# A change to a kernel

A Trainium2 kernel in raw Bass. Each change is traced through the code before it is run; then its result is given, and at the end why.

## The inputs

From the reference program:

~~~python
D_MODEL = 2048
BATCH = 1
SEQ = 256
DEPTH = 1
BRANCH_W = D_MODEL // 2
N_BRANCH = 3
RW_HEAD = 64
RW_HEADS = BRANCH_W // RW_HEAD
RW_DECAY_RANK = 64
RW_AAA_RANK = 64
RW_LN_EPS = 64e-5
RW_COLS = 4 * BRANCH_W + RW_DECAY_RANK + RW_AAA_RANK
SSD_HEAD = 64
SSD_HEADS = BRANCH_W // SSD_HEAD
SSD_GROUPS = 4
SSD_STATE = 128
SSD_CONV = 4
SSD_CHUNK = 128
SSD_XBC = BRANCH_W + 2 * SSD_GROUPS * SSD_STATE
SSD_COLS = BRANCH_W + SSD_XBC + SSD_HEADS
SSD_NORM_EPS = 1e-5
SC_CONV = 3
SC_COLS = 4 * BRANCH_W
GATE_COLS = N_BRANCH * D_MODEL
IN_COLS = RW_COLS + SSD_COLS + SC_COLS + GATE_COLS
NORM_EPS = 1e-6
kernel_name = "hybrid_rwkv7_mamba2_shortconv_gated_merge"
_drawn_inputs = setup_inputs
def setup_inputs(seed: int = 0) -> dict:
    key = jax.random.key(seed)
    ks = jax.random.split(key, 24)
    f32 = jnp.float32
    nrm = lambda k, shape, s: jax.random.normal(k, shape, f32) * s
    dt0 = jnp.exp(jax.random.uniform(ks[14], (DEPTH, SSD_HEADS), f32) * (np.log(0.1) - np.log(0.001)) + np.log(0.001))
    return {
        'x': nrm(ks[0], (BATCH, SEQ, D_MODEL), 1.0),
        'norm_w': 1.0 + nrm(ks[1], (DEPTH, D_MODEL), 0.05),
        'w_in': nrm(ks[2], (DEPTH, D_MODEL, IN_COLS), D_MODEL ** -0.5),
        'rw_mu': jax.random.uniform(ks[3], (DEPTH, RW_COLS), f32),
        'rw_w0': jax.random.uniform(ks[4], (DEPTH, BRANCH_W), f32, -6.0, 1.0),
        'rw_w2': nrm(ks[5], (DEPTH, RW_DECAY_RANK, BRANCH_W), 0.5 * RW_DECAY_RANK ** -0.5),
        'rw_a0': nrm(ks[6], (DEPTH, BRANCH_W), 0.5),
        'rw_a2': nrm(ks[7], (DEPTH, RW_AAA_RANK, BRANCH_W), 0.5 * RW_AAA_RANK ** -0.5),
        'rw_kk': 0.85 + nrm(ks[8], (DEPTH, BRANCH_W), 0.05),
        'rw_ka': 1.0 + nrm(ks[9], (DEPTH, BRANCH_W), 0.05),
        'rw_rk': nrm(ks[10], (DEPTH, RW_HEADS, RW_HEAD), 0.1),
        'rw_ln_w': 1.0 + nrm(ks[11], (DEPTH, BRANCH_W), 0.05),
        'rw_ln_b': nrm(ks[12], (DEPTH, BRANCH_W), 0.01),
        'ssd_conv_w': nrm(ks[13], (DEPTH, SSD_CONV, SSD_XBC), SSD_CONV ** -0.5),
        'ssd_conv_b': nrm(ks[15], (DEPTH, SSD_XBC), 0.01),
        'ssd_dt_bias': dt0 + jnp.log(-jnp.expm1(-dt0)),
        'ssd_a_log': jnp.log(jax.random.uniform(ks[16], (DEPTH, SSD_HEADS), f32, 1.0, 16.0)),
        'ssd_d': 1.0 + nrm(ks[17], (DEPTH, SSD_HEADS), 0.1),
        'ssd_norm_w': 1.0 + nrm(ks[18], (DEPTH, BRANCH_W), 0.05),
        'sc_conv_w': nrm(ks[19], (DEPTH, SC_CONV, BRANCH_W), SC_CONV ** -0.5),
        'w_branch': nrm(ks[20], (DEPTH, N_BRANCH, BRANCH_W, D_MODEL), BRANCH_W ** -0.5),
        'w_out': nrm(ks[21], (DEPTH, D_MODEL, D_MODEL), D_MODEL ** -0.5),
        'final_norm_w': 1.0 + nrm(ks[22], (D_MODEL,), 0.05),
    }
def setup_inputs(seed=0):
    import zlib
    import numpy as np
    out = dict(_drawn_inputs(seed))
    spreads = {}
    factors = {'rw_w2': 8.0,
     'rw_kk': 28.144,
     'rw_ka': 4.437,
     'rw_ln_w': 5.436,
     'rw_ln_b': 41.175,
     'ssd_conv_b': 8.0,
     'ssd_d': 2.846,
     'ssd_norm_w': 3.939}
    for name, (base, spread) in spreads.items():
        noise = np.random.default_rng([zlib.crc32(name.encode()), seed]).standard_normal(out[name].shape)
        drawn = base * np.exp(spread * noise) if base else spread * noise
        out[name] = __import__('jax').numpy.asarray(drawn.astype(out[name].dtype))
    for name, factor in factors.items():
        out[name] = (out[name] * factor).astype(out[name].dtype)
    return out
~~~

## The kernel

This version passes the check below. Parts that the changes do not touch are left out, as marked.

~~~python
from contextlib import ExitStack
import numpy as np
import concourse.bass as bass
from concourse import mybir
F32 = mybir.dt.float32
F32R = mybir.dt.float32r
ALU = mybir.AluOpType
ACT = mybir.ActivationFunctionType
AX = mybir.AxisListType
P = 128
D = 2048
T = 256
W = 1024
KT = D // P
CT = W // P
# ... lines 16 to 29 left out
CL = 64
NC = T // CL
CPB = P // CL
# ... lines 33 to 38 left out
ITER = 20
LAST = 12
# ... lines 41 to 47 left out
LAST_TILES = 6
MAIN_TILES = PRE_TILES + 7 * ITER_TILES + LAST_TILES
SLOTS = 2 * ITER
# ... lines 51 to 59 stand in the diff
    ctx = ExitStack()
    with ctx:
        def sb(name, shape, dt=F32):
            return ctx.enter_context(nc.sbuf_tensor(name, shape, dt))
# ... lines 64 to 72 left out
        ohi = sb("ohi", [P, CT, T], F32R)
        olo = sb("olo", [P, CT, T], F32R)
# ... lines 75 to 78 left out
        kdbd = work[:, 0:1024].rearrange("p (b w c n) -> p b w c n", b=2, w=2, c=CPB)
        uw = work[:, 1024:1536].rearrange("p (q n) -> p q n", q=4)
        yy = work[:, 1536:2048]
        s4 = work[:, 2048:4096].rearrange("p (q n) -> p q n", q=4)
        bc = work[:, 0:2048].rearrange("p (j t) -> p j t", j=8)
        lots = sb("lots", [P, 44, T])
        def lot(a, n=1):
            return lots[:, a, :] if n == 1 else lots[:, a:a + n, :]
        def flat(a, n):
            return lots[:, a:a + n, :].rearrange("p a t -> p (a t)")
        sh = lot(0, 4)
        gg = lot(4, 2)
# ... lines 91 to 97 left out
        ksq, nrm, rin, bon = (lot(n) for n in range(13, 17))
        lshift = lot(15)
        prow = lot(16).rearrange("p (a c) -> p a c", a=2)
        kr = flat(17, 2).rearrange("p (b w t) -> p b w t", b=2, w=2)
        tanhs = lot(19, 2)
        xs2, xst = lot(19), lot(20).rearrange("p (b n) -> p b n", b=2)
        sga, ls, lp = lot(21, 2), lot(23), lot(24)
        seg = flat(21, 3).rearrange("p (e n) -> p e n", e=2)
        vt = lot(25).rearrange("p (b n) -> p b n", b=2)
        xx = flat(26, 2)
        xx4 = xx.rearrange("p (b a n) -> p b a n", b=2, a=4)
# ... lines 109 to 115 stand in the diff
        knrm, krin = lot(11), lot(10)
        cv, cvt = lot(40), lot(41)
        yo, s2g = lot(30), lot(31)
# ... lines 119 to 125 left out
        scb = lot(35, 4)
        scc, scy, scf = lot(39), lot(40), lot(41)
        zp = lot(42, 2)
        sqs = lot(0, 8)
# ... lines 130 to 135 left out
        dskh = sb("dskh", [P, CT])
        ident = sb("ident", [P, P])
        mask4 = sb("mask4", [P, 4, P])
        m16s = sb("m16s", [P, P])
        m16b = lot(13)[:, 0:P]
# ... lines 141 to 146 stand in the diff
        lorat = sb("lorat", [P, 2, P])
        lr = sb("lr", [P, T])
        rowst = sb("rowst", [P, 24])
# ... lines 150 to 155 left out
        st = sb("st", [P, 2, NC, 64])
# ... lines 157 to 164 left out
        ps = ctx.enter_context(nc.psum_tensor("ps", [P, 8, 512], F32))
        A, B, C, E = (ps[:, n, :] for n in range(4, 8))
# ... lines 167 to 181 left out
        names = """f_sum z_ok kdbd_z const_z const_b const_m const_o prm_t prm_ok prm_d x_sq x_rt x_rs x_n x_tr h_hi h_lo ranks_sh lr_ok
            bc_s bc_th bc_ok sc_mm scm_ok dt_v dt_e dt_l dt_ae acs_ok
            dt_tr dat_ok shifted lora_mm tanh_wa sig_wa cum cum_prev exps kk_ok kk_sq kk_mm kk_max kk_rt kk_rin
# ... lines 185 to 191 stand in the diff
        block = ctx.enter_context(nc.Block())
        @block.sync
        def _(sp):
# ... lines 195 to 211 left out
            def load_lora(j):
                sp.dma_start(lorat[0:64, 0, :], rw_w2[0, :, bass.ds(j * P, P)]).then_inc(lora_in, 16)
                sp.dma_start(lorat[64:128, 1, :], rw_a2[0, :, bass.ds(j * P, P)]).then_inc(lora_in, 16)
# ... lines 215 to 283 left out
        def _(pool):
# ... lines 285 to 327 left out
                gp.tensor_tensor(scx[:, 2:2 + T], scb[:, 1, :], scb[:, 2, :], ALU.mult).then_inc(s["sc_cx"], 1)
                pool.wait_ge(s["yc_ok"], j + 1)
                gp.tensor_tensor(ysq, yc, yc, ALU.mult).then_inc(s["ysq_ok"], 1)
# ... lines 331 to 342 left out
            for j in range(CT):
                last = gp.tensor_tensor(sqs[:, j, :], o[:, 1, j, :], o[:, 1, j, :], ALU.mult)
            last.then_inc(s["sq_ok"], 1)
        @block.scalar
        def _(act):
# ... lines 348 to 392 left out
            def half_logits(j):
                act.wait_ge(s["lora_mm"], j + 1)
                sc.activation(tanhs[:, 0, :], A[:, 0:T], ACT.Tanh, scale=0.5, bias=halfb[:, bass.ds(j, 1)])
                sc.activation(tanhs[:, 1, :], C[:, 0:T], ACT.Tanh, scale=0.5,
                              bias=halfb[:, bass.ds(j + CT, 1)]).then_inc(s["tanh_wa"], 1)
            for c in range(PRE):
# ... lines 399 to 407 left out
                if c == 26:
                    act.wait_ge(s["dt_tr"], 1)
                    sc.activation(dat[:].rearrange("p w b h -> p (w b h)"), E[:, 0:64], ACT.Copy).then_inc(s["dat_ok"], 1)
                if c == 4:
                    act.wait_ge(s["const_m"], 1)
                    proj(0, 0, 2, pq[:, 0, 1:1 + T])
                    sc.activation(qq[:, 0, :], ps[:, 2, 0:T], ACT.Copy, scale=omm[:, 32:33]).then_inc(tile_out, 1)
# ... lines 415 to 417 left out
                if c % 4 == 0 and 8 <= c <= 20:
                    for t in range(2):
# ... lines 420 to 424 left out
                        sc.activation(cvt, cv, ACT.Tanh, scale=0.5).then_inc(s["bc_th"], 1)
                if c == 24:
                    act.wait_ge(s["ranks_sh"], 1)
                    sc.activation(lr[0:64, :], lshift[0:64, :], ACT.Tanh)
                    sc.activation(lr[64:128, :], lshift[64:128, :], ACT.Copy).then_inc(s["lr_ok"], 1)
# ... lines 430 to 451 left out
            def main(j, last):
                base = PRE + j * ITER
                strip0 = PRE_STRIPS + j * 5
                nchunks = LAST if last else ITER
                def split(c):
                    split_hi(base + c, c % RING, PRE // RING + j * (ITER // RING) + c // RING + 1)
                for t in range(2 * (LAST + GATES) if last else SLOTS):
# ... lines 459 to 473 left out
                    if t == 21:
                        act.wait_ge(s["shifted"], j * 4 + 4)
                        sc.activation(s2g, sh[:, 3, :], ACT.Tanh, scale=0.5).then_inc(s["g_th"], 1)
                    if t == 4:
# ... lines 478 to 480 left out
                        sc.activation(xx4[:, :, 0:4:3, :], cvk[:, :, 1, :].rearrange("p b (e n) -> p b e n", e=2),
                                      ACT.Copy).then_inc(s["vt_ok"], 1)
# ... lines 483 to 488 left out
                        op.then_inc(s["kdbd_ok"], 1)
                    if t == 8:
                        proj(strip0, 0, BANKS[0], xp[:, 3:3 + T]).then_inc(tile_out, 1)
                        proj(strip0, 1, BANKS[0] + 1, zp[:, 0, :])
                        sc.activation(zp[:, 1, :], ps[:, BANKS[0] + 1, 0:T], ACT.Tanh, scale=0.5).then_inc(tile_out, 1)
                    if t == 10:
                        act.wait_ge(s["acb_in"], j * 16 + 16)
                        for e in range(2):
                            for b in range(2):
                                op = sc.activation(seg[:, e, b * T:(b * T + T) if b == 0 else 384],
                                                   acb[:, e, b * P:T], ACT.Relu, scale=-1.0,
                                                   bias=dat[:, 0, b, bass.ds(2 * j + e, 1)])
# ... lines 501 to 510 stand in the diff
                                      scale=0.5).then_inc(s["xst_ok"], 1)
                    if t == 16:
                        proj(strip0 + 1, 0, BANKS[1], scb[:, 0, :]).then_inc(tile_out, 1)
                        proj(strip0 + 1, 1, BANKS[1] + 1, scb[:, 1, :]).then_inc(tile_out, 1)
                    if t == 15:
                        act.wait_ge(s["sol_tr"], j + 1)
                        for q in range(2, 4):
                            act.dma_start(tb[:, q, :, :], sol_2[8 * q:8 * q + 8, :, :, :]).then_inc(s["t_in"], 16)
# ... lines 519 to 524 stand in the diff
                    if t == V_P1 + 4:
                        act.wait_ge(s["yx_mm"], j + 1)
# ... lines 527 to 549 stand in the diff
                        shift_tile(j + 1, 0, t - 31, BANKS[3], strip0 + 3)
                    if t == 35 and not last:
                        kk_root(j + 1)
# ... lines 553 to 556 left out
            def split_merged(i):
                act.wait_ge(s["mt"], i + 1)
                src = ps[:, 4 + 2 * (i % 2):6 + 2 * (i % 2), :].rearrange("p a (k t) -> p (a k) t", k=2)
                sc.activation(hhi[:, 4 * i:4 * i + 4, :], src, ACT.Copy).then_inc(s["m_hi"], 1)
            for n in range(3):
                if n > 0:
                    base = MAIN_END + n * 4 * GATES
                    act.wait_ge(s["gn_ok"] if n == 1 else s["oa_ok"], CT)
                    act.wait_ge(chunk_used, base)
                    for half in range(2):
                        r = slice(4 * half, 4 * half + 4)
                        sc.activation(ohi[:, r, :], o[:, 2 - n, r, :], ACT.Copy).then_inc(s["osp_hi"], 1)
# ... lines 569 to 588 left out
            def outs(i, tail):
# ... lines 590 to 593 left out
                for b in range(2):
                    act.wait_ge(s["out_ok"], i * 2 + (b + 1))
                    sc.activation(sqd[:, b, :], xtok[:, b, bass.ds(i * OW, OW)], ACT.Square,
                                  accum_out=rowst[:, bass.ds(i + (8 + 4 * b), 1)]).then_inc(s["f_sq"], 1)
# ... lines 598 to 605 left out
            sc.activation(z[:, 1, 1024:D], z[:, 1, 1024:D], ACT.Copy, scale=rowst[:, 5:6]).then_inc(s["f_act"], 1)
# ... lines 607 to 609 left out
        def _(dve):
            v = nc.vector
            tt, ts, stt = v.tensor_tensor, v.tensor_scalar, v.scalar_tensor_tensor
            dve.wait_ge(s["const_m"], 1)
            for e in range(2):
                i = slice(64 - 64 * e, 128 - 64 * e)
# ... lines 616 to 621 stand in the diff
            v.reciprocal(rowst[:, 4:6], rowst[:, 2:4]).then_inc(s["x_rs"], 1)
            dve.wait_ge(s["x_rs"], 1)
            for b in range(2):
                ts(rdiag[:, b, :], ident[:], rowst[:, 4 + b:5 + b], None, ALU.mult).then_inc(s["x_n"], 1)
            dve.wait_ge(s["prm_ok"], 1)
            ts(omm[:], prm[:, MU:MU + 33], -1.0, 1.0, ALU.mult, ALU.add)
            ts(halfb[:], prm[:, W0:W0 + 16], 0.5, None, ALU.mult)
            def split_lo(c, slot, width=CW):
                dve.wait_ge(hi_done, c + 1)
                tt(wlo[:, slot, :, 0:width], raw[:, slot, :, 0:width], whi[:, slot, :, 0:width].bitcast(F32),
                   ALU.subtract).then_inc(lo_done, 1)
# ... lines 633 to 643 left out
            for k in range(KT):
                dve.wait_ge(s["h_hi"], k + 1)
                stt(hlo[:, k, :], ps[:, 4 + k % 4, 0:T], prm[:, NW + k:NW + k + 1], hhi[:, k, :].bitcast(F32),
                    ALU.mult, ALU.subtract).then_inc(s["h_lo"], 1)
# ... lines 648 to 650 left out
            ts(dskh[:], dsk[:], 0.5, None, ALU.mult).then_inc(s["prm_d"], 1)
            def shift(j, w):
                dve.wait_ge(tile_out, PRE_TILES + j * ITER_TILES - 3 + ORDER[w])
                stt(sh[:, w, :], pq[:, w, 0:T], prm[:, bass.ds(j + (MU + w * CT), 1)], qq[:, w, :], ALU.mult, ALU.add
                    ).then_inc(s["shifted"], 1)
            def shift_k(j):
                shift(j, 1)
                dve.wait_ge(s["shifted"], j * 4 + 1)
                ts(kk, sh[:, 1, :], prm[:, bass.ds(j + KK, 1)], None, ALU.mult).then_inc(s["kk_ok"], 1)
            def kk_floor(j):
                dve.wait_ge(s["kk_mm"], j + 1)
                ts(ksq, B[:, 0:T], 1e-24, None, ALU.max).then_inc(s["kk_max"], 1)
# ... lines 663 to 665 left out
            def decays(j):
                dve.wait_ge(s["tanh_wa"], j + 1)
                ts(sga, tanhs, 0.5, 0.5, ALU.mult, ALU.add).then_inc(s["sig_wa"], 1)
                dve.wait_ge(s["sig_wa"], j + 1)
                v.tensor_tensor_scan(ls, restart[:], sga[:, 0, :], 0.0, ALU.mult, ALU.add).then_inc(s["cum"], 1)
            for c in range(PRE):
# ... lines 672 to 681 left out
                if c == 4:
# ... lines 683 to 686 left out
                    stt(dts[:, 1, :], dts[:, 0, :], -1.0, dts[:, 0, :], ALU.mult, ALU.max).then_inc(s["dt_v"], 1)
                if c % 4 == 0 and 8 <= c <= 20:
                    for t in range(2):
# ... lines 690 to 693 left out
                        stt(bc[:, m, :], cvt, 1.0, cv, ALU.add, ALU.mult).then_inc(s["bc_ok"], 1)
                        dve.wait_ge(s["bc_ok"], m + 1)
                if c == 24:
                    dve.wait_ge(s["dt_e"], 1)
                    ts(dts[:, 3, :], dts[:, 2, :], 1.0, None, ALU.add).then_inc(s["dt_v"], 1)
                    dve.wait_ge(s["dt_v"], 2)
                    stt(dts[:, 1, :], dts[:, 3, :], -1.0, dts[:, 2, :], ALU.add, ALU.subtract).then_inc(s["dt_v"], 1)
# ... lines 701 to 703 left out
                    tt(dts[:, 2, :], dts[:, 1, :], dts[:, 5, :], ALU.mult).then_inc(s["dt_v"], 1)
                    dve.wait_ge(s["dt_v"], 5)
                    dve.wait_ge(s["dt_l"], 1)
                    tt(dts[:, 1, :], dts[:, 4, :], dts[:, 2, :], ALU.subtract).then_inc(s["dt_v"], 1)
                    dve.wait_ge(s["dt_v"], 6)
                    stt(dts[:, 5, :], dts[:, 0, :], 0.0, dts[:, 1, :], ALU.max, ALU.add).then_inc(s["dt_v"], 1)
                    dve.wait_ge(s["dt_v"], 7)
                    dve.wait_ge(s["dt_ae"], 1)
                    ts(dts[:, 3, :], dts[:, 5, :], dtc[:, 2:3], -1.0, ALU.mult, ALU.mult).then_inc(s["dt_v"], 1)
                    dve.wait_ge(s["dt_v"], 8)
                    v.tensor_tensor_scan(acs[:], ones[0:16, 0:1].broadcast_to([16, T]), dts[:, 3, :], 0.0,
                                         ALU.mult, ALU.add).then_inc(s["acs_ok"], 1)
                    for g in range(NG):
                        dve.wait_ge(s["sc_mm"], g + 1)
                        tt(scm[:, g, :], ps[:, 4 + g, 0:384], causal[:], ALU.mult).then_inc(s["scm_ok"], 1)
# ... lines 719 to 721 left out
            def gated(n, i):
                for b in range(2):
# ... lines 724 to 730 left out
                    if n == 0:
                        tt(m, sgt[:, b, :], ps[:, b, :], ALU.mult).then_inc(s["gy_ok"], 1)
                    else:
                        tt(gy[:, b, :], sgt[:, b, :], ps[:, b, :], ALU.mult).then_inc(s["gy_ok"], 1)
                        dve.wait_ge(s["gy_ok"], g + 1)
                        tt(m, m, gy[:, b, :], ALU.add).then_inc(s["mg_ok"], 1)
            def main(j, last):
                base = PRE + j * ITER
                nt = PRE_TILES + j * ITER_TILES
                nchunks = LAST if last else ITER
                def col(at):
                    return prm[:, bass.ds(j + at, 1)]
                def scores(b):
# ... lines 744 to 748 left out
                    tt(adt[:], ps[:, 4:6, 256:384], m16s[:].unsqueeze(1).broadcast_to([P, 2, P]), ALU.mult
                       ).then_inc(s["adt_ok"], 1)
# ... lines 751 to 753 left out
                    dve.wait_ge(s["adt_ok"], j * 2 + b + 1)
# ... lines 755 to 760 left out
                def solve_step(k):
# ... lines 762 to 767 left out
                    tt(prod, n.unsqueeze(2).broadcast_to([32, 2, k, k]), x, ALU.mult).then_inc(s["sol_p"], 1)
                    dve.wait_ge(s["sol_p"], j * 9 + k)
                    v.tensor_reduce(sol_t8[:, :, 33 * r + 1:33 * r + 1 + k], prod, AX.X, ALU.add).then_inc(s["sol_r"], 1)
                def solve_corner(k):
# ... lines 772 to 776 left out
                    tt(prod, left.unsqueeze(2).broadcast_to([32, 8, 8, 8]),
                       right.rearrange("p i t -> p t i").unsqueeze(1).broadcast_to([32, 8, 8, 8]), ALU.mult
                       ).then_inc(s["sol_p"], 1)
                    dve.wait_ge(s["sol_p"], j * 9 + k)
                    v.tensor_reduce(dst, prod, AX.X, ALU.add).then_inc(s["sol_r"], 1)
                def seg_times(e, b):
                    r = slice(0, T) if b == 0 else slice(T, 384)
                    return stt(seg[:, e, r].unsqueeze(1), seg[:, e, r].unsqueeze(1),
# ... lines 785 to 791 stand in the diff
                    if t == 0:
                        dve.wait_ge(s["kh_ok"], j + 1)
                        ts(k2, sga[:, 1, :], -1.0, col(KA), ALU.add, ALU.mult).then_inc(s["ka_t"], 1)
                        dve.wait_ge(s["ka_t"], j + 1)
                        stt(k2, k2, 1.0, sh[:, 1, :], ALU.add, ALU.mult).then_inc(s["k2_ok"], 1)
                    if t == 1:
                        dve.wait_ge(s["exps"], j + 1)
                        dve.wait_ge(s["k2_ok"], j + 1)
                        tt(kr[:, :, 1, :], sh[:, 0, :].rearrange("p (b t) -> p b t", b=2),
                           gg[:, 0, :].rearrange("p (b t) -> p b t", b=2), ALU.mult)
                        tt(kd, k2, gg[:, 1, :], ALU.mult)
# ... lines 803 to 806 left out
                        stt(bd, bv, -1.0, gg[:, 1, :], ALU.mult, ALU.mult).then_inc(s["prod_ok"], 1)
# ... lines 808 to 811 left out
                    if t == 22:
                        dve.wait_ge(s["shifted"], j * 4 + 4)
                        dve.wait_ge(s["g_th"], j + 1)
                        stt(s2g, s2g, 1.0, sh[:, 3, :], ALU.add, ALU.mult)
# ... lines 816 to 819 left out
                    if t == 17:
                        dve.wait_ge(s["t_in"], j * 64 + 64)
                        tt(tx.rearrange("p q w (h u) -> p (q w) h u", h=2),
                           tb[:].rearrange("p q w u -> p (q w) u").unsqueeze(2).broadcast_to([P, 8, 2, BLK]),
                           par[:].unsqueeze(1).broadcast_to([P, 8, 2, BLK]), ALU.mult).then_inc(s["tx_ok"], 1)
# ... lines 825 to 850 stand in the diff
                    if t == 9:
                        dve.wait_ge(s["n_in"], j * 64 + 64)
                        for k in range(1, 5):
# ... lines 854 to 872 left out
                    if t == 22:
                        dve.wait_ge(s["x_th"], j + 1)
                        stt(xs2, cvt, 1.0, cv, ALU.add, ALU.mult).then_inc(s["xs_ok"], 1)
                    if t == V_P1 + 1:
                        dve.wait_ge(s["rk_mm"], j + 1)
                        tt(bon, E[:, T:2 * T], sh[:, 2, :], ALU.mult).then_inc(s["bon_ok"], 1)
# ... lines 879 to 896 stand in the diff
                                dve.wait_ge(s["sc_s"], j * 3 + k)
                                op = stt(scy, scx[:, k:k + T], col(SCW + k * CT), scy, ALU.mult, ALU.add)
# ... lines 899 to 923 stand in the diff
                        ts(yo, yo, col(LNW), col(LNB), ALU.mult, ALU.add).then_inc(s["ln_v"], 1)
                        dve.wait_ge(s["ln_v"], j * 4 + 3)
                        tt(yo, yo, bon, ALU.add).then_inc(s["ln_v"], 1)
# ... lines 927 to 932 stand in the diff
            with dve.Fori(0, CT - 1) as j:
                main(j, False)
            main(CT - 1, True)
            gated(0, 0)
            def split_merged(i):
                r = slice(4 * i, 4 * i + 4)
                dve.wait_ge(s["m_hi"], i + 1)
                src = ps[:, 4 + 2 * (i % 2):6 + 2 * (i % 2), :].rearrange("p a (k t) -> p (a k) t", k=2)
                tt(hlo[:, r, :], src, hhi[:, r, :].bitcast(F32), ALU.subtract).then_inc(s["m_lo"], 1)
# ... lines 942 to 972 left out
            def outs(i, tail):
# ... lines 974 to 978 left out
                for b in range(2):
# ... lines 980 to 983 left out
                    tt(xtok[:, b, cols], ps[:, OUT_BANK[i] + b, :], xtok[:, b, cols], ALU.add).then_inc(s["out_ok"], 1)
                for b in range(2):
                    dve.wait_ge(s["out_ok"], i * 2 + (b + 1))
                    tt(z[:, b, cols], xtok[:, b, cols], fnw[:, cols], ALU.mult).then_inc(s["z_ok"], 1)
# ... lines 988 to 996 left out
            for b, half in ((0, 0), (0, 1), (1, 0)):
                part = z[:, b, half * 1024:(half + 1) * 1024]
                ts(part, part, rowst[:, 4 + b:5 + b], None, ALU.mult).then_inc(s["f_ok"], 1)
        @block.tensor
        def _(pe):
            mm, tr = nc.tensor.matmul, nc.tensor.transpose
# ... lines 1003 to 1005 left out
            tr(A[:, P:P + ROWS1], prow[0:ROWS1, 1, :], ident[0:ROWS1, 0:ROWS1]).then_inc(s["prm_t"], 1)
# ... lines 1007 to 1032 left out
            def norm_and_logits(j):
                pe.wait_ge(s["kk_sq"], j + 1)
                mm(B[:, 0:T], head1[:], ksq, start=True, stop=True).then_inc(s["kk_mm"], 1)
                pe.wait_ge(lora_in, j * 32 + 32)
                mm(A[:, 0:T], lorat[0:64, 0, :], lr[0:64, :], start=True, stop=True)
                mm(C[:, 0:T], lorat[64:128, 1, :], lr[64:128, :], start=True, stop=True).then_inc(s["lora_mm"], 1)
            x_by_channel(0, 8)
            for c in range(PRE):
# ... lines 1041 to 1049 left out
                if c == 22:
                    for g in range(NG):
# ... lines 1052 to 1054 left out
                        mm(ps[:, 4 + g, T:384], bg[:, P:T], cg[:, P:T], start=True, stop=True).then_inc(s["sc_mm"], 1)
# ... lines 1056 to 1065 left out
            def gate_half(n, i, y, b, first=False):
# ... lines 1067 to 1074 left out
                if y == GATE_Q and first:
                    pe.wait_ge(tile_out, MAIN_TILES)
                    pe.wait_ge(s["oc_ok"], CT)
# ... lines 1078 to 1104 left out
            def main(j, last):
# ... lines 1106 to 1108 left out
                def score(b):
                    for e in range(2):
# ... lines 1111 to 1115 left out
                        mm(dst[:, T:2 * T], bd[r, c], krb, start=True, stop=True).then_inc(s["score_mm"], 1)
                for t in range(2 * (LAST + GATES) if last else SLOTS):
# ... lines 1118 to 1124 left out
                    if t == 33 and not last:
                        pe.wait_ge(s["var_rt"], j + 1)
                        norm_and_logits(j + 1)
                    if t == 3:
                        pe.wait_ge(s["prod_ok"], j + 1)
                        for b in range(2):
                            tr(E[:, b * T:b * T + P], kd[:, b * P:(b + 1) * P], ident[:])
                            op = tr(E[:, b * T + P:b * T + T], bd[:, b * P:(b + 1) * P], ident[:])
                        op.then_inc(s["tr_kb"], 1)
# ... lines 1134 to 1160 stand in the diff
                                op = mm(B[r, 32 * q:32 * q + 32], s4[r, q, 2 * P + 32 * i:2 * P + 32 * i + 32], tx[r, q, 1, :],
                                        start=True, stop=True)
                        op.then_inc(s["p1_mm"], 1)
                    if t == V_P1 + 1:
                        pe.wait_ge(s["p1_ok"], j + 1)
                        for q in range(4):
                            for i in (0, 2, 3, 1):
                                r = slice(32 * i, 32 * i + 32)
                                if q == i == 0:
                                    mm(A[0:64, 0:32], p1[r, 0:2, :].rearrange("p q n -> p (q n)"), tx[r, q, 0, :],
# ... lines 1171 to 1174 left out
                    if t == V_P1 + 2:
                        pe.wait_ge(s["t32_ok"], j + 1)
                        pe.wait_ge(s["xv_ok"], j + 1)
# ... lines 1178 to 1194 left out
                    if t == V_P1 + 4:
                        pe.wait_ge(s["yx_ok"], j + 1)
                        for q in range(4):
                            for c in range(CPB):
# ... lines 1199 to 1202 left out
                                else:
                                    op = mm(B[w, n], t32[w, q, :], yy[w, n], start=False, stop=True, skip_group_check=True)
                        op.then_inc(s["uw_mm"], 1)
                    if t == V_P1 + 5:
                        pe.wait_ge(s["uw_ok"], j + 1)
                        for q in range(4):
                            r = slice(q * P, q * P + P)
                            mm(A[:, r], uw[:, q, :], s4[:, q, 3 * P:4 * P], start=q == 0, stop=False,
                               skip_group_check=True)
                        for q in range(4):
                            b, e = q // 2, q % 2
# ... lines 1214 to 1250 stand in the diff
                        pe.wait_ge(s["xs_ok"], j + 1)
                        pe.wait_ge(s["nm_ok"], j * 2 + 2)
# ... lines 1253 to 1259 stand in the diff
                            h = slice(64 * e, 64 * e + 64)
                            mm(E[h, T:2 * T], xst[:, 0, h], seg[:, e, 0:T], start=True, stop=False, skip_group_check=True)
# ... lines 1262 to 1271 stand in the diff
                main(j, False)
            main(CT - 1, True)
            for n in range(3):
# ... lines 1275 to 1336 left out
~~~

## The check

Each version is built for the chip and then run in the instruction-level simulator with its race detector on. The run must end, and the outputs must be finite and agree with the reference within bounds. A version can fail by a data race, a semaphore race, a deadlock, NaN or inf, wrong values, a read of memory that it has not written, or a refusal by the build. The simulator fills memory that was never written with NaN and refuses most reads of bytes that still belong to an earlier tile.

## Change 1, to the kernel above

~~~diff
--- before.py
+++ after.py
@@ -51,9 +51,9 @@
 AHEAD = 2
 ORDER = (1, 0, 2, 3)
 V_P1 = 17
-V_XT = 25
-V_YB = 27
-V_ST = V_P1 + 7
+V_ST = V_P1 + 6
+V_XT = V_ST + 1
+V_VAR = V_ST + NC
 def build_program(nc, x, norm_w, w_in, rw_mu, rw_w0, rw_w2, rw_a0, rw_a2, rw_kk, rw_ka, rw_rk, rw_ln_w, rw_ln_b,
                   ssd_conv_w, ssd_conv_b, ssd_dt_bias, ssd_a_log, ssd_d, ssd_norm_w, sc_conv_w, w_branch, w_out,
                   final_norm_w, out):
@@ -109,7 +109,7 @@
         yz = flat(26, 2).rearrange("p (q n) -> p q n", q=4)
         tx = lot(28).rearrange("p (q w n) -> p q w n", q=4, w=2)
         p1 = lot(29)[:, 0:P].rearrange("p (q n) -> p q n", q=4)
-        ys, yc, ysq = lot(28), lot(29), lot(12)
+        yc, ysq = lot(29), lot(12)
         rdiag = lot(17).rearrange("p (b t) -> p b t", b=2)
         fnw = flat(32, 8)
         z = flat(0, 16).rearrange("p (b n) -> p b n", b=2)
@@ -141,6 +141,7 @@
         par = sb("par", [P, 2, BLK])
         head1 = sb("head1", [P, P])
         ones = sb("ones", [P, P])
+        centre = sb("centre", [P, P])
         causal = sb("causal", [P, 384])
         restart = sb("restart", [P, T])
         eps3 = sb("eps3", [P, 3])
@@ -185,7 +186,7 @@
             kh_ok ka_t k2_ok rk_ok rk_mm bon_ok bv_ok prod_ok tr_vk tr_kb vt_ok kdbd_ok score_mm score_ok adt_ok
             ad_ok n_in sol_p sol_r sol_tr t_in tx_ok p1_mm p1_ok d_mm t32_ok
             xv_mm xv_ok u_mm u_ok yx_mm yx_ok uw_mm uw_ok yz_mm yz_ok z_in nm_mm
-            nm_ok state_mm state_ok y_mm ys_ok mean_mm yc_ok ysq_ok var_mm var_rt ln_v g_th oa_ok sc_cx sc_s sc_b sc_f oc_hi oc_ok x_s x_th xs_ok z2_ok x_tr2 xst_ok
+            nm_ok state_mm state_ok y_mm yc_ok ysq_ok var_mm var_rt ln_v g_th oa_ok sc_cx sc_s sc_b sc_f oc_hi oc_ok x_s x_th xs_ok z2_ok x_tr2 xst_ok
             acs_st acb_in seg_ok seg_e seg_g yb_mm ob_d ob_ok sq_ok gn_mm gn_rt gn_r gn_ok osp_hi osp_lo gy_ok
             mg_ok mt m_hi m_lo out_mm out_ok f_sq f_act f_rs f_ok stored"""
         s = {n: sem(n) for n in names.split()}
@@ -501,10 +502,6 @@
                         op.then_inc(s["seg_ok"], 1)
                         act.wait_ge(s["seg_ok"], j + 1)
                         sc.activation(seg, seg, ACT.Exp, scale=-1.0).then_inc(s["seg_e"], 1)
-                    if t == 9:
-                        act.wait_ge(s["xv_mm"], j + 1)
-                        sc.activation(xx4[:, :, 1:3, :], E[:, 0:T].rearrange("p (b e n) -> p b e n", b=2, e=2),
-                                      ACT.Copy).then_inc(s["xv_ok"], 1)
                     if t == V_XT + 1:
                         act.wait_ge(s["x_tr2"], j + 1)
                         sc.activation(xst.rearrange("p b n -> p (b n)"), E[:, 0:T], ACT.Copy,
@@ -519,6 +516,9 @@
                     if t == V_P1 + 1:
                         act.wait_ge(s["p1_mm"], j + 1)
                         sc.activation(p1, B[:, 0:P].rearrange("p (q n) -> p q n", q=4), ACT.Copy).then_inc(s["p1_ok"], 1)
+                        act.wait_ge(s["xv_mm"], j + 1)
+                        sc.activation(xx4[:, :, 1:3, :], C[:, 0:T].rearrange("p (b e n) -> p b e n", b=2, e=2),
+                                      ACT.Copy).then_inc(s["xv_ok"], 1)
                     if t == V_P1 + 3:
                         act.wait_ge(s["u_mm"], j + 1)
                         sc.activation(uu, B, ACT.Copy).then_inc(s["u_ok"], 1)
@@ -527,23 +527,23 @@
                         sc.activation(yy, A, ACT.Copy).then_inc(s["yx_ok"], 1)
                         act.wait_ge(s["x_s"], j * 4 + 4)
                         sc.activation(cvt, cv, ACT.Tanh, scale=0.5).then_inc(s["x_th"], 1)
-                    if t == V_P1 + 5:
+                    if t == V_P1 + 4:
                         act.wait_ge(s["uw_mm"], j + 1)
                         sc.activation(uw.rearrange("p q n -> p (q n)"), B, ACT.Copy).then_inc(s["uw_ok"], 1)
                     if t == 24:
                         proj(strip0 + 2, 0, BANKS[2], scb[:, 2, :]).then_inc(tile_out, 1)
                         proj(strip0 + 2, 1, BANKS[2] + 1, scb[:, 3, :])
                         sc.activation(scc, ps[:, BANKS[2] + 1, 0:T], ACT.Tanh, scale=0.5).then_inc(tile_out, 1)
-                    if t == V_P1 + 6:
+                    if t == V_P1 + 5:
                         act.wait_ge(s["yz_mm"], j + 1)
                         sc.activation(yz.rearrange("p q n -> p (q n)"), A, ACT.Copy).then_inc(s["yz_ok"], 1)
-                    if t == 32:
+                    if t == 28:
                         act.wait_ge(s["sc_f"], j + 1)
                         sc.activation(ohi[:, bass.ds(j, 1), :], scf.unsqueeze(1), ACT.Copy).then_inc(s["oc_hi"], 1)
-                    if t == V_ST + NC:
+                    if t == V_ST + NC - 1:
                         act.wait_ge(s["y_mm"], j + 1)
-                        sc.activation(ys, B[:, 0:T], ACT.Copy).then_inc(s["ys_ok"], 1)
-                    if t == V_ST + NC + 3:
+                        sc.activation(yc, B[:, 0:T], ACT.Copy).then_inc(s["yc_ok"], 1)
+                    if t == V_VAR + 1:
                         act.wait_ge(s["var_mm"], j + 1)
                         sc.activation(nrm, C[:, 0:T], ACT.Sqrt, scale=1.0 / 64, bias=eps3[:, 1:2]).then_inc(s["var_rt"], 1)
                     if t in (31, 32) and not last:
@@ -616,6 +616,7 @@
                 v.tensor_copy(st[i, e, :, :], ident[i, i].unsqueeze(1).broadcast_to([64, NC, 64]))
             v.tensor_copy(mask4[:, 3, :], mask4[:, 1, :])
             tt(mask4[:, 2, :], mask4[:, 0, :], m16s[:], ALU.subtract)
+            stt(centre[:], head1[:], -1.0 / 64, ident[:], ALU.mult, ALU.add)
             v.tensor_reduce(par[:].rearrange("p h u -> p (h u)"), m16b.rearrange("p (a n) -> p n a", a=4), AX.X, ALU.add
                             ).then_inc(s["const_o"], 1)
             dve.wait_ge(s["x_rt"], 1)
@@ -785,7 +786,7 @@
                                dat[:, 1, b, bass.ds(2 * j + e, 1)],
                                scm[:, bass.ds(j // 2, 1), r], ALU.mult, ALU.mult)
                 for t in range(2 * (LAST + GATES) if last else SLOTS):
-                    if t % 2 == 0 and t // 2 < nchunks and t != V_ST + 2:
+                    if t % 2 == 0 and t // 2 < nchunks and t != V_ST + 1:
                         split_lo(base + t // 2 + AHEAD, (t // 2 + AHEAD) % RING)
                     if t >= 2 * nchunks and t % 2 == 0:
                         gate_split(0, 0, t // 2 - nchunks + AHEAD)
@@ -825,26 +826,31 @@
                     if t == V_P1 + 2:
                         dve.wait_ge(s["d_mm"], j + 1)
                         tt(t32, A[:, 0:P].rearrange("p (q n) -> p q n", q=4), tx[:, :, 0, :], ALU.add).then_inc(s["t32_ok"], 1)
-                    if t == V_P1 + 6:
+                    if t == V_P1 + 5:
                         dve.wait_ge(s["yz_ok"], j + 1)
                         for e in range(2):
                             h = slice(64 * e, 64 * e + 64)
                             op = tt(yz[h, e:4:2, :], yz[h, e:4:2, :], kr[h, :, 1, :], ALU.add)
                         op.then_inc(s["z_in"], 1)
-                    if t == V_P1 + 7:
+                    if t == V_P1 + 6:
                         for b in range(2):
                             dve.wait_ge(s["nm_mm"], j * 2 + b + 1)
+                            if b == 0:
+                                for e in range(2):
+                                    h = slice(64 * e, 64 * e + 64)
+                                    op = ts(st[h, e, 1, :], C[h, T:T + 64], gg[h, 0, CL - 1:CL], None, ALU.mult)
+                                op.then_inc(s["state_ok"], 1)
                             tt(nm[:, b], ps[:, 6 + b, 0:2 * CPB * 64].rearrange("p (e c n) -> p e c n", e=2, c=CPB),
                                ident[:].rearrange("p (e n) -> p e n", e=2).unsqueeze(2).broadcast_to([P, 2, CPB, 64]),
                                ALU.add).then_inc(s["nm_ok"], 1)
-                    if V_ST + 1 <= t < V_ST + NC:
-                        c = t - V_ST - 1
-                        dve.wait_ge(s["state_mm"], j * (NC - 1) + c + 1)
+                    if V_ST + 1 <= t < V_ST + NC - 1:
+                        c = t - V_ST
+                        dve.wait_ge(s["state_mm"], j * (NC - 2) + c)
                         for e in range(2):
                             h = slice(64 * e, 64 * e + 64)
                             op = ts(st[h, e, c + 1, :], A[h, 0:64], gg[h, 0, CL * c + CL - 1:CL * c + CL], None, ALU.mult)
                         op.then_inc(s["state_ok"], 1)
-                    if t == V_ST + 2 and t // 2 < nchunks:
+                    if t == V_ST + 1 and t // 2 < nchunks:
                         split_lo(base + t // 2 + AHEAD, (t // 2 + AHEAD) % RING)
                     if t == 8:
                         stt(bon, sh[:, 0, :], col(RK), k2, ALU.mult, ALU.mult).then_inc(s["rk_ok"], 1)
@@ -879,18 +885,8 @@
                     if t == 20:
                         dve.wait_ge(tile_out, nt + 2)
                         stt(zp[:, 1, :], zp[:, 1, :], 1.0, zp[:, 0, :], ALU.add, ALU.mult).then_inc(s["z2_ok"], 1)
-                    if t == V_YB + 1:
-                        dve.wait_ge(s["yb_mm"], j + 1)
-                        stt(cv, xs2, dskh[:, bass.ds(j, 1)], E[:, T:2 * T], ALU.mult, ALU.add).then_inc(s["ob_d"], 1)
-                        dve.wait_ge(s["ob_d"], j + 1)
-                        dve.wait_ge(s["z2_ok"], j + 1)
-                        stt(o[:, 1, bass.ds(j, 1), :], cv.unsqueeze(1), 0.5, zp[:, 1:2, :], ALU.mult, ALU.mult
-                            ).then_inc(s["ob_ok"], 1)
-                    if t == V_ST + NC + 1:
-                        dve.wait_ge(s["mean_mm"], j + 1)
-                        stt(yc, C[:, 0:T], -1.0 / 64, ys, ALU.mult, ALU.add).then_inc(s["yc_ok"], 1)
-                    if t == 29:
-                        dve.wait_ge(s["ob_ok"], j + 1)
+                    if t == V_XT + 2:
+                        dve.wait_ge(s["xs_ok"], j + 1)
                         dve.wait_ge(s["sc_cx"], j + 1)
                         for k in range(3):
                             if k:
@@ -899,25 +895,22 @@
                             else:
                                 op = ts(scy, scx[:, 0:T], col(SCW), None, ALU.mult)
                             op.then_inc(s["sc_s"], 1)
-                    if t == 30:
                         stt(scc, scc, 1.0, scb[:, 3, :], ALU.add, ALU.mult)
                         dve.wait_ge(s["sc_s"], j * 3 + 3)
                         stt(scy, scy, 0.5, scb[:, 0, :], ALU.mult, ALU.mult).then_inc(s["sc_b"], 1)
                         dve.wait_ge(s["sc_b"], j + 1)
                         tt(scf, scy, scc, ALU.mult).then_inc(s["sc_f"], 1)
-                    if t == 31 and not last:
-                        shift_k(j + 1)
-                    if t == 33:
+                    if t == V_VAR + 1:
+                        dve.wait_ge(s["yb_mm"], j + 1)
+                        dve.wait_ge(s["sc_f"], j + 1)
+                        stt(cv, xs2, dskh[:, bass.ds(j, 1)], E[:, T:2 * T], ALU.mult, ALU.add).then_inc(s["ob_d"], 1)
+                        dve.wait_ge(s["ob_d"], j + 1)
+                        dve.wait_ge(s["z2_ok"], j + 1)
+                        stt(o[:, 1, bass.ds(j, 1), :], cv.unsqueeze(1), 0.5, zp[:, 1:2, :], ALU.mult, ALU.mult
+                            ).then_inc(s["ob_ok"], 1)
+                    if t == V_VAR + 2:
                         dve.wait_ge(s["var_rt"], j + 1)
                         v.reciprocal(rin, nrm).then_inc(s["ln_v"], 1)
-                    if t == 33 and not last:
-                        shift(j + 1, 0)
-                        kk_floor(j + 1)
-                    if t == 33:
-                        dve.wait_ge(s["oc_hi"], j + 1)
-                        tt(olo[:, bass.ds(j, 1), :], scf.unsqueeze(1), ohi[:, bass.ds(j, 1), :].bitcast(F32),
-                           ALU.subtract).then_inc(s["oc_ok"], 1)
-                    if t == 34:
                         dve.wait_ge(s["ln_v"], j * 4 + 1)
                         tt(yo, yc, rin, ALU.mult).then_inc(s["ln_v"], 1)
                         dve.wait_ge(s["ln_v"], j * 4 + 2)
@@ -927,6 +920,15 @@
                         dve.wait_ge(s["ln_v"], j * 4 + 4)
                         stt(o[:, 0, bass.ds(j, 1), :], yo.unsqueeze(1), 0.5, s2g.unsqueeze(1), ALU.mult, ALU.mult
                             ).then_inc(s["oa_ok"], 1)
+                    if t == 30:
+                        dve.wait_ge(s["oc_hi"], j + 1)
+                        tt(olo[:, bass.ds(j, 1), :], scf.unsqueeze(1), ohi[:, bass.ds(j, 1), :].bitcast(F32),
+                           ALU.subtract).then_inc(s["oc_ok"], 1)
+                    if t == 31 and not last:
+                        shift_k(j + 1)
+                    if t == 33 and not last:
+                        shift(j + 1, 0)
+                        kk_floor(j + 1)
                     if t == 35 and not last:
                         kk_recip(j + 1)
                         decays(j + 1)
@@ -1134,27 +1136,25 @@
                         score(0)
                         pe.wait_ge(s["shifted"], j * 4 + 3)
                         for b in range(2):
-                            tr(C[:, b * T:b * T + P], sh[:, 2, b * P:(b + 1) * P], ident[:])
+                            mm(C[:, b * T:b * T + P], sh[:, 2, b * P:(b + 1) * P], centre[:], start=True, stop=True)
+                        for b in range(2):
                             op = tr(C[:, b * T + P:b * T + T], kr[:, b, 0, :], ident[:])
                         op.then_inc(s["tr_vk"], 1)
                     if t == 5:
                         pe.wait_ge(s["score_ok"], j * 4 + 2)
                         pe.wait_ge(s["adt_ok"], j * 2 + 1)
                         score(1)
-                    if t == 7:
+                    if t == V_P1:
+                        pe.wait_ge(s["rk_ok"], j + 1)
+                        pe.wait_ge(s["kdbd_ok"], j + 1)
                         pe.wait_ge(s["score_ok"], j * 4 + 4)
-                        pe.wait_ge(s["adt_ok"], j * 2 + 2)
-                        pe.wait_ge(s["kdbd_ok"], j + 1)
+                        pe.wait_ge(s["tx_ok"], j + 1)
+                        mm(E[:, T:2 * T], head1[:], bon, start=True, stop=True).then_inc(s["rk_mm"], 1)
                         for q in range(4):
                             b, e = q // 2, q % 2
-                            op = mm(E[:, q * 64:q * 64 + 64], s4[:, q, 0:P], vt[:, b, 64 * e:64 * e + 64],
+                            op = mm(C[:, q * 64:q * 64 + 64], s4[:, q, 0:P], vt[:, b, 64 * e:64 * e + 64],
                                     start=True, stop=True)
                         op.then_inc(s["xv_mm"], 1)
-                    if t == V_P1:
-                        pe.wait_ge(s["rk_ok"], j + 1)
-                        pe.wait_ge(s["tx_ok"], j + 1)
-                        pe.wait_ge(s["xv_ok"], j + 1)
-                        mm(E[:, T:2 * T], head1[:], bon, start=True, stop=True).then_inc(s["rk_mm"], 1)
                         for q in range(4):
                             for i in range(4):
                                 r = slice(32 * i, 32 * i + 32)
@@ -1214,37 +1214,41 @@
                             r, h, i = slice(q * P, q * P + P), slice(64 * e, 64 * e + 64), slice(64 - 64 * e, 128 - 64 * e)
                             op = mm(A[i, r], vt[:, b, h], s4[:, q, P:2 * P], start=False, stop=q >= 2, skip_group_check=True)
                         op.then_inc(s["yz_mm"], 1)
-                    if t == V_P1 + 6:
                         pe.wait_ge(s["bon_ok"], j + 1)
                         for b in range(2):
                             for e in range(2):
                                 h = slice(64 * e, 64 * e + 64)
                                 mm(ps[:, 6 + b, e * P:e * P + P], uw[:, 2 * b + e, :], kdbd[:, b, 1, :, h],
                                    start=e == 0, stop=False, skip_group_check=True)
-                        for b in range(2):
                             for e in range(2):
                                 h = slice(64 * e, 64 * e + 64)
                                 op = mm(ps[64 - 64 * e:128 - 64 * e, 6 + b, e * P:e * P + P], vt[:, b, h], kdbd[:, b, 0, :, h],
                                         start=False, stop=e == 1, skip_group_check=True)
+                            if b == 0:
+                                for w in (1, 0):
+                                    for e in range(2):
+                                        h, i = slice(64 * e, 64 * e + 64), slice(64 - 64 * e, 128 - 64 * e)
+                                        op = mm(C[h, T:T + 64], kdbd[:, 0, w, 0, h], uw[:, e, i] if w else vt[:, 0, h],
+                                                start=False, stop=w == 0, skip_group_check=True)
                             op.then_inc(s["nm_mm"], 1)
-                    if V_ST <= t < V_ST + NC:
-                        c = t - V_ST
+                    if V_ST <= t < V_ST + NC - 1:
+                        c = t - V_ST + 1
                         b = c // CPB
-                        if c == 0:
-                            pe.wait_ge(s["nm_ok"], j * 2 + 2)
+                        pe.wait_ge(s["state_ok"], j * (NC - 1) + c)
+                        if c == 1:
                             pe.wait_ge(s["z_in"], j + 1)
                         else:
-                            pe.wait_ge(s["state_ok"], j * (NC - 1) + c)
-                        for e in range(2):
-                            if c < NC - 1:
+                            pe.wait_ge(s["nm_ok"], j * 2 + 2)
+                        if c < NC - 1:
+                            for e in range(2):
                                 op = mm(A[64 * e:64 * e + 64, 0:64], nm[:, b, e, c % CPB, :], st[:, e, c, :],
                                         start=True, stop=True)
-                        if c < NC - 1:
                             op.then_inc(s["state_mm"], 1)
-                        for e in range(2):
-                            u = slice(CL * (c % CPB), CL * (c % CPB) + CL)
-                            op = mm(B[64 * e:64 * e + 64, CL * c:CL * c + CL], st[:, e, c, :], yz[:, 2 * b + e, u],
-                                    start=True, stop=True)
+                        for g in (0, 1) if c == 1 else (c,):
+                            for e in range(2):
+                                u = slice(CL * (g % CPB), CL * (g % CPB) + CL)
+                                op = mm(B[64 * e:64 * e + 64, CL * g:CL * g + CL], st[:, e, g, :], yz[:, 2 * (g // CPB) + e, u],
+                                        start=True, stop=True)
                         if c == NC - 1:
                             op.then_inc(s["y_mm"], 1)
                     if t == V_XT:
@@ -1253,7 +1257,7 @@
                         for b in range(2):
                             op = tr(E[:, b * P:b * P + P], xs2[:, b * P:b * P + P], ident[:])
                         op.then_inc(s["x_tr2"], 1)
-                    if t == V_YB:
+                    if t == V_VAR:
                         pe.wait_ge(s["xst_ok"], j + 1)
                         pe.wait_ge(s["seg_g"], j + 1)
                         for e in range(2):
@@ -1262,10 +1266,6 @@
                             op = mm(E[h, T + P:2 * T], xst[:, 1, h], seg[:, e, T:384], start=False, stop=True,
                                     skip_group_check=True)
                         op.then_inc(s["yb_mm"], 1)
-                    if t == V_ST + NC:
-                        pe.wait_ge(s["ys_ok"], j + 1)
-                        mm(C[:, 0:T], head1[:], ys, start=True, stop=True).then_inc(s["mean_mm"], 1)
-                    if t == V_ST + NC + 2:
                         pe.wait_ge(s["ysq_ok"], j + 1)
                         mm(C[:, 0:T], head1[:], ysq, start=True, stop=True).then_inc(s["var_mm"], 1)
             with pe.Fori(0, CT - 1) as j:
~~~

### Trace

1. Hunks in order.
- Constants: `V_ST`=23, `V_XT`=24, `V_VAR`=27 (`CL`=64, `NC`=4, `CPB`=2).
- `ys` and the semaphores `ys_ok`, `mean_mm` go; `centre` [P,P] is added (512 B per partition).
- ACT: the `xv` copy moves from t 9 and bank E to t 18 and bank C; the `uw` and `yz` copies come a slot earlier; `oc_hi` moves to 28; `yc` is written by ACT at t 26; `var_rt` is at 28.
- DVE setup: `centre` = ident - head1/64.
- DVE main: the deferred split goes to t 24; `z_in` to 22; the nm block to 23, now also writing `st[h, e, 1, :]` from `C[h, T:T + 64]`; the state copies run at t 24, 25; short conv at 26; `yb`, layer norm and `oc_ok` are rearranged.
- PE: v goes through `centre`; `xv_mm` moves to t 17 in C; the nm matmuls to t 22 with four extra products into `C[h, T:T + 64]`; the chunk loop covers c = 1..3 at t 23..25; `yb` and variance at 27.

2. `centre`. Is the algebra sound? `mm(C[...], sh[:, 2, ...], centre[:])` gives out[t,n] = sum over k of sh[k,t]·centre[k,n], the transposed v less its head mean, if head1 is the block of ones its use suggests. The mean matmul that left is thereby replaced, since y is linear in v through `vt`. `bon` still multiplies uncentred `sh[:, 2, :]`, and is added after the norm. Where head1 is filled, and the PE wait covering `centre`, are in lines left out. `const_o` comes after the `stt` on DVE.

3. `xv_mm` in C (bank 6), t 17. The removed block waited `adt_ok` j*2+2. Does B, written next by `p1_mm`, still hold columns 256:384 being read for `adt`? `tx_ok` is waited. It comes from a later DVE instruction, after DVE itself waited `adt_ok` (`dve.wait_ge(s["adt_ok"], j * 2 + b + 1)`); that closes it. `kdbd_ok` and `score_ok` j*4+4 moved along. The ACT read of C is `xv_ok`, which PE waits at `V_P1 + 2`, before bank 6 is written at t 22.

4. Four products into C columns 256:320. They use `start=False`. The first nm matmul of b=0 has start=True, with lhsT `uw[:, 0, :]` of 128 columns, so it writes all four quadrants. The Trainium skill's PSUM page says such a matmul clears the written bits of the whole 2 KiB bank on those quadrants. Thus w=1 overwrites and w=0 adds, on halves that are different quadrants for e=0 and 1. Bank 7, for b=1, does not matter here, and its `bon` columns were consumed under `bon_ok`.

5. Is the value right? The old chunk 0 product was nm[:,0,e,0,:].T @ st[:,e,0,:], with identity in rows i and, for a zero starting state, zero in rows h. What remains is nm[i].T = kdbd[:,0,1,0,h].T @ uw[:,e,i] + kdbd[:,0,0,0,h].T @ vt[:,0,h]. That is exactly the printed operands. The gate `gg[h, 0, CL-1:CL]` is the old c=0 gate.

6. Counts. `state_mm`: PE increments at c=1,2, two per j. DVE waits j*(NC-2)+c: for j=0 1 and 2, for j=3 7 and 8, for j=7 15 and 16. `state_ok`: once at t 23 and at t 24, 25, three per j; PE waits j*3+1, +2, +3. No cycle: DVE at t 23 needs only `nm_mm`, issued by PE at t 22. `nm_mm` is two per j, with the first increment now on the last product for b=0, so `C[h, T:T+64]` is complete when DVE reads it.

7. The chunk loop on PE, t=23, j=0, c=1, b=0. It waits `state_ok` >= 1 and `z_in` >= 1. The `nm_ok` wait sits only in the else branch. The next instruction is
`op = mm(A[64 * e:64 * e + 64, 0:64], nm[:, b, e, c % CPB, :], st[:, e, c, :], ...)`,
which reads nm[:,0,e,1,:]. Who writes it? DVE at t 23:
`op = ts(st[h, e, 1, :], ...)`, `op.then_inc(s["state_ok"], 1)`, and only then `tt(nm[:, b], ...).then_inc(s["nm_ok"], 1)`.
So `state_ok`=1 arrives before nm[:,0] is written.

8. Could `z_in` close it? It is incremented at DVE t 22, before the nm block; no. Could a PE wait at the next block help? `V_XT` waits `nm_ok` j*2+2, but at t 24, after the read. Could a projection wait in lines 1118 to 1124 cover it? A chunk used at t 22 or 23 is number 11, whose low split DVE issues at t=18, ahead of nm. The split deferred to t 24 is chunk 14 and not needed yet. The removed code waited `nm_ok` j*2+2 at c==0, which covered every nm read; that wait is gone for c==1.

9. Does a middle trip differ? For j=3, PE waits `state_ok` >= 10 and `z_in` >= 4. DVE's increment to 10 precedes the tt that raises `nm_ok` to 7. The same hole exists for every j, j=7 included. For every j the matmul can meet bytes of nm not yet written in this trip. c=2, 3 wait `nm_ok` j*2+2, and st[:,e,1] itself is covered, so only nm[:,0] at c=1 is unordered.

10. Remaining places. A at c=1: its last reader is the ACT yz copy, ordered through `yz_ok` then `z_in`. B at c=1 takes chunks 0 and 1; its reader, the uw copy, was waited at `uw_ok`. `yc` on lot 29 replaces p1, whose PE reads precede `y_mm`. Short conv: scy is lot 40 (= cv) and scf lot 41 (= cvt), written at t 26 after the `xs_ok` wait. cv is rewritten at t 28 after `sc_f`. Variance writes C after `ysq_ok`, which follows `yc_ok`, `y_mm` and the last `state_ok`, so DVE's reads of C are over. New memory is 512 B per partition; the total cannot be formed.

11. Weighing. The algebra, counts and bank use hold as printed. The missing order between DVE's write of nm[:,0] and PE's read at c=1 exists on every schedule, and PE is released by the very instruction just before that write. A race detector should report it in the first trip. Wrong values would be a later face of the same fault. The forecast is a data race on nm.

Verdict before the run: it fails with a data race (chance of passing: 5 in 100).

### Result

The version failed with a data race.

~~~text
RaceCondition: Single-core race (core 0)
READ(lots) without proper synchronization with prior op WRITE(lots) which is DVE instruction #186, but this READ is only synchronized with DVE instructions through #185.
Prior Instruction I-2966 : DVE TensorTensor out=[dt.float32@lots_set+2304:[[11264, 128], [1, 256]]] in=[dt.float32@ps_set+3072:[[4096, 128], [1, 256]], dt.float32@ident_set:[[128, 128], [64, 2], [0, 2], [1, 64]]] op=AluOpType.add  update:S[nm_ok]++1
Current Instruction I-5097 :  PE Matmult wait:S[z_in]>=R[PE_tmp_4675] out=[dt.float32@ps_set+2048:[[4096, 64], [1, 64]]] in=[dt.float32@st_set+64:[[512, 128], [1, 64]], dt.float32@lots_set+2368:[[11264, 128], [1, 64]]] start_tensor_calc=True stop_tensor_calc=True tile_size=(128, 64) tile_position=(0, 0) 
~~~

## Trying a fix

Steps 7 to 9 found this. I-2966 is the DVE `tt` writing nm[:, 0] at lots offset 2304, #186. I-5097 is PE's c=1 product reading nm[:, 0, 0, 1, :] at 2368, 2304 plus 64, ordered only through #185. It needs a wait for `nm_ok` at j * 2 + 1.

~~~diff
--- before.py
+++ after.py
@@ -1238,4 +1238,5 @@
                         if c == 1:
                             pe.wait_ge(s["z_in"], j + 1)
+                            pe.wait_ge(s["nm_ok"], j * 2 + 1)
                         else:
                             pe.wait_ge(s["nm_ok"], j * 2 + 2)
~~~

PE at c=1 now waits for the `tt` that fills nm[:, 0]; c=2 and c=3 keep their wait for both blocks. The first `nm_ok` increment of a trip needs only `nm_mm` from t 22, so no cycle arises. The uncounted second increment follows the first on DVE. The remaining risk is a second fault hidden behind the race: a moved read of E, C or a shared lot, or an order resting on left-out lines. Chance of passing: 84 in 100.

The patched version passed the check.

The run confirms that the wait for `nm_ok` at j * 2 + 1 ends the reported race and that no further fault stops the check; the patched version was not run on a chip. The patch cures the fault. It gives up only the overlap of PE's c=1 block with DVE's add into nm[:, 0], and keeps the rest of the change. For the two products into `A`, which read nm, that overlap was the fault itself; the products into `B` do not read nm and are held back only because they stand behind the same wait. No other printed read of nm needs mending.

## Why change 1 failed

The rule is in the code: a semaphore value covers only work up to the instruction that increments it. A wait on `state_ok` therefore says nothing about a `tt` that DVE issues later. Before the change, PE waited for both `nm_ok` increments of the trip at c == 0, ahead of every product.

A chip could be harmed too (not run). Engines synchronize only through semaphores, by the Trainium skill's architecture page, and PE is released just before the write begins, so it can read stale nm.

The trace in hindsight. The forecast was right. Steps 7 and 8 decided it, and they hold. The recount gives `state_ok` 10, `z_in` 4 and `nm_ok` 7 for j=3, and `state_mm` waits 7 and 8, as stated. Step 8's dismissal of a projection wait rested partly on left-out lines; the result settles it. The clean findings of steps 2 to 6 and 10 are supported by the patched version passing the simulator, which settles nothing about the chip.

To carry over. When a wait moves into one branch, as here where the first product of a chain is given its own producer, list every operand that the other branch reads. Check for each that some remaining wait, directly or through a chain of waits, can be met only after that operand's write.
